# A change to a kernel

A Trainium2 kernel in Tile. Each change is traced through the code before it is run; then its result is given, and at the end why.

## The inputs

From the reference program:

~~~python
D_MODEL = 1024
BATCH = 1
SEQ = 256
DEPTH = 2
N_A = DEPTH // 2
N_B = DEPTH - N_A
N_DENSE = (DEPTH + 1) // 2
N_MOE = DEPTH // 2
CONV_WIDTH = 3
HEAD_DIM = 64
N_HEADS = D_MODEL // (2 * HEAD_DIM)
V_DIM = 2 * HEAD_DIM
D_FF = 256 * ((8 * D_MODEL // 3 + 255) // 256)
N_EXPERTS = 8
TOP_K = 2
D_FF_EXPERT = 7 * D_MODEL // 2
Q_BLOCK = 128
EPS = 1e-6
kernel_name = "yoco_shortconv_diffattn_moe"
_drawn_inputs = setup_inputs
def setup_inputs(seed: int = 0) -> dict:
    key = jax.random.key(seed)
    ks = jax.random.split(key, 24)
    D = D_MODEL
    f32 = jnp.float32
    def nrm(k, shape, scale):
        return jax.random.normal(k, shape, f32) * scale
    def gain(k, shape):
        return 1.0 + 0.02 * jax.random.normal(k, shape, f32)
    kv_width = 2 * N_HEADS * HEAD_DIM + N_HEADS * V_DIM
    return {
        "x": jax.random.normal(ks[0], (BATCH, SEQ, D), f32),
        "ln_mix": gain(ks[1], (DEPTH, D)),
        "ln_ffn": gain(ks[2], (DEPTH, D)),
        "conv_w_in": nrm(ks[3], (N_A, D, 3 * D), D ** -0.5),
        "conv_w": nrm(ks[4], (N_A, CONV_WIDTH, D), CONV_WIDTH ** -0.5),
        "conv_w_out": nrm(ks[5], (N_A, D, D), D ** -0.5),
        "ln_kv": gain(ks[6], (D,)),
        "w_kv": nrm(ks[7], (D, kv_width), D ** -0.5),
        "k_norm": gain(ks[8], (HEAD_DIM,)),
        "attn_w_q": nrm(ks[9], (N_B, D, 2 * N_HEADS * HEAD_DIM), D ** -0.5),
        "q_norm": gain(ks[10], (N_B, HEAD_DIM)),
        "lam_params": nrm(ks[11], (N_B, 4, HEAD_DIM), 0.1),
        "sub_norm": gain(ks[12], (N_B, V_DIM)),
        "attn_w_o": nrm(ks[13], (N_B, N_HEADS * V_DIM, D), (N_HEADS * V_DIM) ** -0.5),
        "ffn_w_gu": nrm(ks[14], (N_DENSE, D, 2 * D_FF), D ** -0.5),
        "ffn_w_down": nrm(ks[15], (N_DENSE, D_FF, D), D_FF ** -0.5),
        "router_w": nrm(ks[16], (N_MOE, D, N_EXPERTS), D ** -0.5),
        "moe_w_gu": nrm(ks[17], (N_MOE, N_EXPERTS, D, 2 * D_FF_EXPERT), D ** -0.5),
        "moe_w_down": nrm(ks[18], (N_MOE, N_EXPERTS, D_FF_EXPERT, D), D_FF_EXPERT ** -0.5),
    }
def setup_inputs(seed=0):
    import zlib
    import numpy as np
    out = dict(_drawn_inputs(seed))
    spreads = {}
    factors = {'ln_kv': 2.851, 'k_norm': 4.676, 'q_norm': 2.86, 'sub_norm': 3.72}
    for name, (base, spread) in spreads.items():
        noise = np.random.default_rng([zlib.crc32(name.encode()), seed]).standard_normal(out[name].shape)
        drawn = base * np.exp(spread * noise) if base else spread * noise
        out[name] = __import__('jax').numpy.asarray(drawn.astype(out[name].dtype))
    for name, factor in factors.items():
        out[name] = (out[name] * factor).astype(out[name].dtype)
    return out
~~~

## The kernel

This version passes the check below. Parts that the changes do not touch are left out, as marked.

~~~python
import math
from contextlib import ExitStack
from functools import partial
import concourse.bass as bass
import concourse.tile as tile
from concourse import mybir
from concourse._compat import with_exitstack
from concourse.masks import make_identity
F32 = mybir.dt.float32
F32R = mybir.dt.float32r
I32 = mybir.dt.int32
AF = mybir.ActivationFunctionType
# ... lines 13 to 15 left out
P = 128
EPS = 1e-6
NEG = -1e30
CUTS = [(0, 512), (512, 512)]
SPLIT, RAW, ROOMS, PAIRS = 4, 5, 7, 5
ORDER = "BBYYYXXXBBXXBYYSSSSXH"
WARM, N_WARM = 14, (0, 2, 2, 4)
GROUP, GROUPS, AT_ONCE = 32, 3, 2
SLOTS = GROUP * GROUPS
TURNS = [0, 5, 1, 2, 6, 3, 4, 7]
LIGHT = 5
CONV = [6, 7, 10, 13]
# ... lines 28 to 40 left out
def trunk(ctx: ExitStack, tc: tile.TileContext, x, ln_mix, ln_ffn, conv_w_in, conv_w, conv_w_out,
# ... lines 42 to 45 left out
    KD = D // P
    NT = x.shape[1] // P
    NE = moe_w_gu.shape[1]
    FE = moe_w_down.shape[2]
    F = ffn_w_down.shape[1]
    PE, ACT, DVE = mybir.EngineType.PE, mybir.EngineType.Activation, mybir.EngineType.DVE
    LAM_INIT = 0.8 - 0.6 * math.exp(-0.3)
    assert NT == 2 and KD == 8
    const = ctx.enter_context(tc.tile_pool(name="const", bufs=1))
    small = ctx.enter_context(tc.tile_pool(name="small", bufs=4))
    psum = ctx.enter_context(tc.tile_pool(name="psum", bufs=4, space=PSUM))
    split = ctx.enter_context(tc.tile_pool(name="split", bufs=SPLIT))
    rawp = ctx.enter_context(tc.tile_pool(name="raw", bufs=RAW))
    hTp = ctx.enter_context(tc.tile_pool(name="hT", bufs=3))
    pairs = ctx.enter_context(tc.tile_pool(name="pairs", bufs=PAIRS))
    rooms = ctx.enter_context(tc.tile_pool(name="rooms", bufs=ROOMS))
    n_ = [0]
    def nm(s):
        n_[0] += 1
        return f"{s}_{n_[0]}"
    def room(*dims, dt=F32, pool=rooms):
        t = pool.tile([P, 2048], F32, tag="raw", name=nm("room"))
        t = t.bitcast(dt) if dt is not F32 else t
        names = "abc"[:len(dims)]
        spec = f"p ({' '.join(names)}) -> p {' '.join(names)}"
        return t[:, :math.prod(dims)].rearrange(spec, **dict(zip(names, dims)))
# ... lines 72 to 84 left out
        for part in src:
# ... lines 86 to 151 left out
    def rows(acc, aT, w, first, last, outer="all", f0=0, at=(), cuts=CUTS):
# ... lines 153 to 189 left out
    ident = const.tile([P, P], F32, tag="ident", name="ident")
    make_identity(nc, ident)
    mhalf = const.tile([P, 16], F32, tag="mhalf", name="mhalf")
# ... lines 193 to 201 left out
    for _ in range(WARM):
# ... lines 203 to 236 left out
    def new_T():
        t = room(2, KD, P, dt=F32R, pool=hTp)
        return t[:, 0], t[:, 1]
    def untransposed(t):
        return t.rearrange("p k n -> p (k n)")
# ... lines 242 to 246 left out
    class Norm:
        def __init__(self):
            self.hT, self.r = {}, {}
        def half(self, t, b, acc=None):
# ... lines 251 to 255 left out
            for k in range(4):
                nc.tensor.transpose(pt[:, k], xs[t][:, (4 * b + k) * P:(4 * b + k + 1) * P], ident)
# ... lines 258 to 261 left out
        def turn(self, t, b, acc=None):
            def run():
                with tc.high_priority():
                    self.half(t, b, acc)
            return run
# ... lines 267 to 271 left out
    N = Norm()
# ... lines 273 to 278 left out
    bT, uT = room(KD, NT * P), room(KD, NT * P)
    z_ = [room(2, KD, P, dt=F32R) for _ in range(NT)]
    zT = [(z[:, 0], z[:, 1]) for z in z_]
    bc_, uz_ = room(2, NT, 512), room(2, NT, 512)
    def in_tile(c0, at=(), v=None):
        ps = [bank("A") for _ in range(NT)]
        cols(ps, N.of, halves(load(col_src(w, c0, 512)) if v is None else v, g_mix0), "t", at)
        return ps
    def to_T(src, dst):
        pt = bank3()
        for k in range(4):
            nc.tensor.transpose(pt[:, k], src[:, k * P:(k + 1) * P], ident)
# ... lines 291 to 293 left out
    def conv(h, t, u):
        def run():
            to_T(u[t], uT[:, 4 * h:4 * h + 4, t * P:(t + 1) * P])
            z = uz_[:, 1, t].rearrange("p (j n) -> p j n", n=P)
            for j in range(4):
                k = 4 * h + j
                nc.scalar.activation(z[:, j], uT[:, k, t * P:(t + 1) * P], AF.Copy, scale=cw[2][:, k:k + 1])
                for i in range(2):
                    c0 = 0 if t else 2 - i
                    nc.vector.scalar_tensor_tensor(z[:, j, c0:], uT[:, k, t * P - 2 + i + c0:(t + 1) * P - 2 + i],
                                                   cw[i][:, k:k + 1], z[:, j, c0:], op0=ALU.mult, op1=ALU.add)
# ... lines 305 to 312 left out
    at = [(CONV[0], N.turn(1, 0)), (CONV[1], N.turn(1, 1)), (CONV[2], N.rms(0)), (CONV[3], N.rms(1))]
    for h in range(2):
        b = scaled(in_tile(h * 512, at, None if h else w_in0), 0)
# ... lines 316 to 323 left out
        for t in range(NT):
            ut = uz_[:, 0, t]
            nc.vector.scalar_tensor_tensor(ut, pv[t], N.r[t], c[t], op0=ALU.mult, op1=ALU.mult)
            u.append(ut)
        at = [(3, conv(h, 0, u)), (6, conv(h, 1, u))]
    late_consts()
    acc = accs()
    rows(acc, zT, halves(load(row_src(conv_w_out[0], 0, 512))), True, False, "hh", 0,
         at=[(2, conv(1, 0, u)), (4, conv(1, 1, u))])
    N = Norm()
    rows(acc, zT, halves(load(row_src(conv_w_out[0], 512, 512))), False, True, "hh", 4,
         at=[(10, N.turn(0, 0, acc)), (12, N.turn(0, 1, acc))])
    def glu_T(a, n, ah, al):
        m = n // P
        pt = bank3()
        for k in range(m):
            nc.tensor.transpose(pt[:, k], a[:, k * P:(k + 1) * P], ident)
# ... lines 341 to 343 left out
    misc = room(2, 1024)
    act_ = room(4, 512)
    aT_ = [room(2, 2, 512, dt=F32R) for _ in range(2)]
    groups = [(f, min(512, F - f)) for f in range(0, F, 512)]
    groups.insert(1, groups.pop())
    pend = None
    for gi, (f, n) in enumerate(groups):
        pg = [bank() for _ in range(NT)]
        v = halves(load(col_src(ffn_w_gu[0], f, n)), g_ffn0)
        if gi == 0:
            cols(pg, N.of, v, "t", [(1, N.turn(1, 0, acc)), (3, N.turn(1, 1, acc)), (8, N.rms(0)),
# ... lines 355 to 359 left out
        for t in range(NT):
            a = act_[:, 2 * (gi % 2) + t]
            nc.scalar.activation(a[:, :n], pg[t][:, :n], AF.Silu, scale=N.r[t])
            act.append(a)
        pu = [bank() for _ in range(NT)]
# ... lines 365 to 369 left out
        def turn_act(n=n, act=act, aT=aT, gi=gi):
            for t in range(NT):
                aT.append(glu_T(act[t], n, aT_[gi % 2][:, t, 0], aT_[gi % 2][:, t, 1]))
        if pend:
            rows(acc, pend[0], halves(load(row_src(ffn_w_down[0], pend[1], pend[2]))), gi == 1, False,
                 at=[(4, turn_act)])
# ... lines 376 to 379 left out
    rows(acc, pend[0], halves(load(row_src(ffn_w_down[0], pend[1], pend[2]))), False, True, "hh",
         at=[(10, N2.turn(0, 0, acc)), (12, N2.turn(0, 1, acc))])
    N = N2
    places[:] = [[in_split] * 4]
    local = ctx.enter_context(tc.tile_pool(name="local", bufs=2, reuse_waits="tile"))
    misc = room(2, 1024)
    heads = [room(2, 4, NT * P, dt=F32R) for _ in range(3)]
    weights = [None, room(4, 2, NT * P)]
    probs = [None, room(2, 8, P, dt=F32R)]
    values = [room(4, 512, dt=F32R, pool=pairs) for _ in range(2)]
    weights[0] = misc[:, 1].rearrange("p (h c n) -> p h c n", h=4, c=2)
    probs[0] = room(2, 4, P, dt=F32R)
    sq_ = [0]
    mask = local.tile([P, 512], F32, tag="ah", name="mask", bufs=1)[:, :2 * P]
    nc.gpsimd.memset(mask, 0.0)
    nc.gpsimd.affine_select(mask[:, P:], mask[:, P:], pattern=[[-1, P]], compare_op=ALU.is_ge,
                            fill=NEG, base=0, channel_multiplier=1)
    class Normed:
        def __init__(self, ps, groups, width, pre):
            self.ps, self.groups, self.width = ps, groups, width
# ... lines 400 to 402 left out
            ss = small.tile([P, 8], F32, tag="gss", name=nm("gss"))[:, :groups]
            nc.vector.tensor_reduce(ss, sq.rearrange("p (g w) -> p g w", w=width), axis=AX.X, op=ALU.add)
            self.r = rstd_of(ss, groups, 1.0 / width, pre)
        def scale(self):
            g, w = self.groups, self.width
            self.kn = local.tile([P, 512], F32, tag="act", name=nm("kn"), bufs=3)
            nc.vector.tensor_tensor(self.kn.rearrange("p (g w) -> p g w", w=w),
                                    self.ps.rearrange("p (g w) -> p g w", w=w),
                                    self.r[:, :, None].to_broadcast([P, g, w]), op=ALU.mult)
        def turn(self, g, hi, lo):
            pt = bank3()
            for k in range(4):
                nc.tensor.transpose(pt[:, k], self.kn[:, k * P:(k + 1) * P], ident)
            evac_by(hi, lo, pt, g)
    class Heads:
        def __init__(self, ps, g, room):
            self.ps, self.g, self.n = ps, g, {}
            self.h, self.l = room[:, 0], room[:, 1]
        def norm(self, t):
            def run():
                self.n[t] = Normed(self.ps[t], 8, 64, N.r[t].to_broadcast([P, 8]))
# ... lines 424 to 426 left out
        def turn(self, t):
            s = slice(t * P, (t + 1) * P)
            return lambda: self.n[t].turn(self.g, self.h[:, :, s], self.l[:, :, s])
    def value(ps, t, room):
        return lambda: evac_by(room[:, 2 * t], room[:, 2 * t + 1], ps[t], N.r[t])
    class Softmax:
# ... lines 433 to 436 left out
        def scores(self, h0, n):
            q, k, nk = self.q, self.k, self.nk
            qs = slice(self.t * P, (self.t + 1) * P)
            def run():
                ps = [bank(), bank()]
                for h in range(h0, h0 + n):
                    for c in range(2):
                        d = slice(c * 64, c * 64 + 64)
                        mm3(ps[c][:, (h - h0) * nk:(h - h0 + 1) * nk], q.h[d, h, qs], q.l[d, h, qs],
                            k.h[d, h, :nk], k.l[d, h, :nk], True, True)
                for h in range(h0, h0 + n):
                    for c in range(2):
                        s = weights[self.t][:, h, c]
                        nc.vector.tensor_tensor_reduce(
                            out=s, in0=ps[c][:, (h - h0) * nk:(h - h0 + 1) * nk], in1=mask[:, 2 * P - nk:],
                            scale=1.0, scalar=-3.0e38, op0=ALU.add, op1=ALU.max,
# ... lines 453 to 470 left out
        def combine(self):
# ... lines 472 to 475 left out
            nc.gpsimd.tensor_tensor(p0, p0, p1, op=ALU.add)
        def turn(self):
            n = self.t + 1
            self.ph, self.pl = probs[self.t][:, 0], probs[self.t][:, 1]
            for b in range(n):
                pt = bank3()
                for j in range(4):
                    h, kb = divmod(4 * b + j, n)
                    nc.tensor.transpose(pt[:, j], self.sm[h, 0][:, kb * P:(kb + 1) * P], ident)
                evac(self.ph[:, 4 * b:4 * b + 4], self.pl[:, 4 * b:4 * b + 4], pt)
    mixed = {}
    def mix(sm, v, i):
        def run():
            n = sm.t + 1
            po = bank()
            for h in range(4):
                s = slice(h * P, (h + 1) * P)
# ... lines 493 to 500 left out
    def out_T(i, t):
        return lambda: mixed[i, t].turn(g_o, oT[t][0][:, 4 * i:4 * i + 4], oT[t][1][:, 4 * i:4 * i + 4])
# ... lines 503 to 505 left out
    ps_ = [[bank("A") for _ in range(NT)] for _ in src]
# ... lines 507 to 511 left out
    oT = [new_T() for _ in range(NT)]
    def part(i, j, f):
        return lambda: w_[i][j][f]()
    events = (
        N.turn(1, 0, acc), N.turn(1, 1, acc), N.rms(0), N.rms(1),
        k0.norm(0), k0.norm(1), k0.scale(0), k0.turn(0), k0.scale(1), k0.turn(1),
        q0.norm(0), q0.norm(1), q0.scale(0), q0.turn(0), q0.scale(1), q0.turn(1),
        s00.scores(0, 4), s00.join, s00.combine, s01.scores(0, 2), s01.scores(2, 2), s01.join, s01.combine,
        s00.turn, s01.turn,
        k1.norm(0), k1.norm(1), k1.scale(0), k1.turn(0), k1.scale(1), k1.turn(1),
        q1.norm(0), q1.norm(1), q1.scale(0), q1.turn(0), q1.scale(1), q1.turn(1),
        s10.scores(0, 4), s10.join, s10.combine, s11.scores(0, 2), s11.scores(2, 2), s11.join, s11.combine,
        s10.turn, s11.turn,
# ... lines 525 to 527 left out
        *(part(i, j, f) for i in range(1, 8) for j in range(4) for f in (1, 2)))
    events = list(zip(ATTENTION, events))
    def at(i):
        n = {8: 16, 10: 16}.get(i, 1)
        return [((math.floor(p) - 16 * i) // n, f) for p, f in sorted(events, key=lambda e: e[0])
                if 16 * i <= p < 16 * i + 16]
    def of_(i):
# ... lines 535 to 544 stand in the diff
        src = w.rearrange("(k p) (two n) -> two k p n", p=P, two=2)[up][:, :, f:f + n]
        return [[(slice(0, n), src[k])] for k in range(KD)]
    def down_rooms(w, f, n, apart=False):
        how = "(r p i) n -> r p i n" if n == 2048 else "(r i p) n -> r p i n"
        src = w[f:f + n].rearrange(how, p=P, i=2)
        if apart:
            return [[(slice(i * D, i * D + D), src[r][:, i]) for i in range(2)] for r in range(n // 256)]
        return [[(None, src[r])] for r in range(n // 256)]
    def load_room(parts):
        r = new_room()
        for c, src in parts:
            nc.sync.dma_start(by_rows(r) if c is None else r[:, c], src)
        return r
    def in_order(experts_, last=False):
        late_ = []
        for j, (gu, down) in enumerate(experts_):
            for f, n in chunks:
                m = len(late_) // 2
                yield from gate_up_rooms(gu, f, n, 0)
                yield from late_[:m]
                yield from gate_up_rooms(gu, f, n, 1)
                yield from late_[m:]
                late_ = down_rooms(down, f, n, last and j == NE - 1 and f + n == FE)
        yield from late_
    numbers = {}
    def weights_of(e):
# ... lines 571 to 584 stand in the diff
    info = [small.tile([P, 2], F32, tag=f"info{t}", name=f"info{t}", bufs=1) for t in range(NT)]
    for t in range(NT):
        nc.gpsimd.iota(info[t][:, :1], pattern=[[1, 1]], base=t * P + 1, channel_multiplier=1,
                       allow_small_or_imprecise_dtypes=True)
    dram = ctx.enter_context(tc.tile_pool(name="dram", bufs=1, space=bass.MemoryType.DRAM))
# ... lines 590 to 599 stand in the diff
                            base=-1, channel_multiplier=0)
    hh = [untransposed(i) for i in new_T()]
# ... lines 602 to 607 stand in the diff
        def __init__(self, t):
            self.t, self.xg = t, {}
            self.hf = hf[t].rearrange("p (k n) -> p k n", n=P)
            self.ss = small.tile([P, 2], F32, tag="ss2", name=nm("ss"))
        def residual(self, b):
            residual(acc2, self.t, b)
            if b:
                nc.sync.dma_start(before[self.t * P:self.t * P + P], xs[self.t])
        def gain(self, b):
            s = slice(b * 512, b * 512 + 512)
            self.xg[b] = local.tile([P, 512], F32, tag="act", name=nm("xg"), bufs=3)
            nc.vector.tensor_mul(self.xg[b], xs[self.t][:, s], g_row[b])
        def high(self, b):
            s = slice(b * 512, b * 512 + 512)
            nc.scalar.activation(hh[self.t][:, s], self.xg[b], AF.Copy)
        def low(self, b):
            s = slice(b * 512, b * 512 + 512)
            nc.vector.tensor_sub(hl[self.t][:, s], self.xg[b], hh[self.t][:, s].bitcast(F32))
        def turn(self, b):
            self.pt = bank3()
            for k in range(4):
                nc.tensor.transpose(self.pt[:, k], xs[self.t][:, (4 * b + k) * P:(4 * b + k + 1) * P], ident)
        def turned(self, b):
            nc.scalar.activation(self.hf[:, 4 * b:4 * b + 4], self.pt, AF.Copy)
        def rms(self):
# ... lines 633 to 635 left out
            nc.gpsimd.tensor_tensor(self.ss[:, 0:1], self.ss[:, 0:1], self.ss[:, 1:2], op=ALU.add)
# ... lines 637 to 643 left out
        def choose(self):
            self.lg = pl = small.tile([P, NE], F32, tag="lg", name=nm("lg"))
            nc.vector.tensor_copy(pl, self.pl[:, :NE])
            other = pl[:, None, :].to_broadcast([P, NE, NE])
            own = pl[:, :, None].to_broadcast([P, NE, NE])
# ... lines 649 to 651 left out
            nc.vector.tensor_tensor(eq, other, own, op=ALU.is_equal)
# ... lines 653 to 655 left out
            nc.vector.tensor_reduce(rank, gt, axis=AX.X, op=ALU.add)
            self.sel = local.tile([P, NE], F32, tag=f"sel{self.t}", name=nm("sel"), bufs=1)
            nc.vector.tensor_scalar(self.sel, rank, 2.0, None, op0=ALU.is_lt)
        def place(self):
            pp = bank()
            for t in range(self.t + 1):
                nc.tensor.matmul(pp[:, :NE], tri if t == self.t else ones, way[t].sel, start=t == 0, stop=t == self.t)
            self.pp = pp
# ... lines 664 to 669 stand in the diff
            nc.vector.tensor_reduce(mx, self.lg, axis=AX.X, op=ALU.max, negate=True)
            self.e = small.tile([P, NE], F32, tag="e", name=nm("e"))
            nc.scalar.activation(self.e, self.lg, AF.Exp, bias=mx)
        def gated(self):
            e = self.e
            nc.vector.tensor_mul(e, e, self.sel)
            es = small.tile([P, 1], F32, tag="es", name=nm("es"))
# ... lines 677 to 683 stand in the diff
            self.oh, self.ps = [], {}
            self.xe = xe_[0]
            xe_.append(xe_.pop(0))
        def one_hot(self, t):
            o = local.tile([P, P], F32R, tag="oh", name=nm("oh"))
            nc.vector.tensor_scalar(o, iota[:, :P], self.pos[t], None, op0=ALU.is_equal)
            self.oh.append(o)
        def products(self, b, t):
# ... lines 692 to 694 left out
                self.ps[b] = ps[:, :n * SLOTS].rearrange("p (j s) -> p j s", s=SLOTS)
            for j in range(n):
                for i, part in enumerate((hh[t], hl[t])):
                    nc.tensor.matmul(self.ps[b][:, j], part[:, (b + j) * P:(b + j + 1) * P], self.oh[t][:, :SLOTS],
                                     start=t + i + j == 0, stop=t == NT - 1 and i == 1 and j == n - 1)
        def out(self, b):
            if b // self.n % 2:
# ... lines 702 to 712 stand in the diff
            self.own = small.tile([P, 1], F32, tag="own", name=nm("own"))
            nc.vector.tensor_copy(self.own, pb[:, n:n + 1])
            nc.scalar.activation(self.way, pb[:, :NT * P], AF.Copy)
        def factors(self, pb):
            for g in range(GROUPS):
                nc.tensor.matmul(pb[:, g:g + 1], every[:, g], self.own, start=True, stop=True)
            self.r = small.tile([P, GROUPS], F32, tag="re", name=nm("re"))
            nc.vector.tensor_copy(self.r, pb[:, :GROUPS])
    class Fetch:
        r = None
        def __init__(self, pos, groups):
            self.pos, self.groups = pos, groups
            self.xe = xe_[0]
            xe_.append(xe_.pop(0))
        def one_hot(self):
            self.oh = []
            for t in range(NT):
                o = local.tile([P, P], F32, tag="oh", name=nm("oh"))
                nc.vector.tensor_scalar(o, iota[:, :P], self.pos[t], None, op0=ALU.is_equal)
                self.oh.append(o)
        def numbers(self):
            pb = misc_[0]
            n = 2
            for t in range(NT):
# ... lines 737 to 745 stand in the diff
            nc.vector.tensor_copy(got[:, :n], pb[:, :n])
            self.got, self.mine = got, got[:, 2:3] if n == 3 else got[:, :1]
            number = small.tile([P, 1], I32, tag="tokens", name=nm("tokens"))
            nc.vector.tensor_scalar(number, got[:, :1], -1.0, 0.0, op0=ALU.add, op1=ALU.max)
            m = self.groups * GROUP
            nc.gpsimd.indirect_dma_start(out=rows_[:m], out_offset=None, in_=before[:, :],
                                         in_offset=bass.IndirectOffsetOnAxis(ap=number[:m, :1], axis=0))
        def scale(self):
            self.way = local.tile([P, NT * P], F32R, tag="back", name=nm("back"))
            nc.vector.tensor_scalar(self.way, iota, self.mine, None, op0=ALU.is_equal)
            m = self.groups * GROUP
            nc.scalar.activation(rows_[:m], rows_[:m], AF.Copy, scale=self.got[:m, 1:2])
        def turn(self, b):
            pt = misc_[b].rearrange("p (k n) -> p k n", n=P)
            for k in range(4):
                nc.tensor.transpose(pt[:, k], rows_[:, (4 * b + k) * P:(4 * b + k + 1) * P], ident)
            for k in range(4):
                dst, g = self.xe[:, 4 * b + k], g_ffn1[:, 4 * b + k:4 * b + k + 1]
                if k % 2:
                    nc.vector.tensor_scalar(dst, pt[:, k, :SLOTS], g, None, op0=ALU.mult)
                else:
                    nc.scalar.activation(dst, pt[:, k, :SLOTS], AF.Copy, scale=g)
        def first_steps(self):
            return [self.one_hot, self.numbers]
        def last_steps(self):
            return [lambda: (self.scale(), self.turn(0)), lambda: self.turn(1)]
    def pos_of(e):
        return [posm[:, t, e:e + 1] for t in range(NT)]
    xe_ = [keep[:, i * KD * SLOTS:(i + 1) * KD * SLOTS].rearrange("p (k s) -> p k s", s=SLOTS) for i in range(2)]
    every = keep[:, 2 * KD * SLOTS:2 * KD * SLOTS + GROUPS * P].rearrange("p (g n) -> p g n", n=P)
    twice = keep[:, 15 * P:]
    acc2 = accs()
    with tc.manual_schedule(engines={PE, ACT, DVE}):
        W0, W1 = way
        g0 = Gather(pos_of(0), at_once=AT_ONCE)
# ... lines 781 to 783 left out
        for i in range(6):
            cols(ps_[i], N.of, of_(i), "t", at(i))
        fetch(2)
        g_row = [local.tile([P, 512], F32, tag="a" + i, name=nm("g_row"), bufs=1) for i in "hl"]
# ... lines 788 to 790 left out
        fetch(12)
        rows(acc2, oT, of_(6), True, False, "hk", 0, at(6))
        def warm(n):
            pw = bank()
            for _ in range(3 if n == 0 else 0):
                nc.tensor.transpose(pw[:, :P], ident, ident)
            for _ in range(n):
                nc.tensor.matmul(pw, hh[0][:, :P], hh[0][:, :512], start=True, stop=True)
        events += sorted(zip(ROUTE, (
            *(partial(f, b) for w in way for f in (w.residual, w.gain, w.high, w.low, w.turn, w.turned, w.products)
              for b in range(2)),
            *(f for w in way for f in (w.rms, w.choose, w.place, w.placed, w.gates, w.gated)),
            *(partial(g0.one_hot, t) for t in range(NT)),
            *(partial(g0.products, b, t) for t in range(NT) for b in range(0, KD, AT_ONCE)),
            *(partial(g0.out, b) for b in range(0, KD, AT_ONCE)),
# ... lines 806 to 811 stand in the diff
    acc_ = [bank("B") for _ in range(GROUPS)]
    for g in range(GROUPS):
        nc.gpsimd.tensor_copy(every[:, g].rearrange("p (j s) -> p j s", s=GROUP),
                              ident[:, None, g * GROUP:(g + 1) * GROUP].to_broadcast([P, P // GROUP, GROUP]))
    aT_e = [local.tile([P, 512], F32, tag="a" + i, name=nm("a" + i), bufs=1) for i in "hlm"]
    H = P // 2
# ... lines 818 to 823 stand in the diff
        def wide(self, n, rooms_of, at=()):
            h = n // 4
            for k in range(KD):
                r = rooms_of()
                run_at(at, k)
                for g in self.groups:
                    x = self.xe[:, k, g * GROUP:(g + 1) * GROUP]
                    for j in range(4):
                        nc.tensor.matmul(gu_[g][32 * j:32 * j + 32, :h], x, r[:, j * h:j * h + h],
                                         start=k == 0, stop=k == KD - 1)
        def gated(self, n):
            h = n // 4
            self.s = []
            for g in self.groups:
                s = local.tile([P, 512], F32, tag="act", name=nm("act"), bufs=3)
                r = self.gather.r
                nc.scalar.activation(s[:, :h], gu_[g][:, :h], AF.Silu, scale=1.0 if r is None else r[:, g:g + 1])
                self.s.append(s)
        def act(self, n):
            h = n // 4
            for g, s in enumerate(self.s):
                r = self.gather.r
                if r is None:
                    nc.vector.tensor_mul(s[:, :h], gu_[g][:, :h], s[:, :h])
                else:
                    nc.vector.scalar_tensor_tensor(s[:, :h], gu_[g][:, :h], r[:, g:g + 1], s[:, :h],
                                                   op0=ALU.mult, op1=ALU.mult)
        def turn(self, n):
            h = n // 4
            for g in reversed(self.groups):
                ps = (misc_ + gu_[2:])[g]
                for c in range(h // P):
                    of = slice(c // 2 * 2 * P + c % 2, (c // 2 + 1) * 2 * P, 2) if n == 2048 else slice(c * P, c * P + P)
                    nc.tensor.transpose(ps[:, c * P:(c + 1) * P], self.s[g][:, of], ident)
                if g == 1:
                    nc.vector.tensor_copy(aT_e[g][:, :h], ps[:, :h])
                else:
                    nc.scalar.activation(aT_e[g][:, :h], ps[:, :h], AF.Copy)
        def block(self, n, g, i):
            j, c = divmod(i, n // 4 // P)
            return aT_e[g][:, c * P + j * GROUP:c * P + (j + 1) * GROUP]
        def down_last(self, n, rooms_of):
            m = n // P
            for i in range(m):
                if i % 2 == 0:
                    r = rooms_of()
                for h in range(2):
                    for g in self.groups:
                        j = 2 * h + (i + g) % 2
                        c = i % 2 * D + h * 512
# ... lines 874 to 880 stand in the diff
                nc.vector.tensor_copy(y[H:, c], acc_[1][H * h:H * h + H])
            for h in range(2):
                c = slice(h * 512, h * 512 + 512)
                for t in range(NT):
                    po = (misc_ + gu_)[2 * h + t]
                    nc.tensor.matmul(po, self.gather.way.bitcast(F32)[:, t * P:(t + 1) * P], y[:, c], start=True, stop=True)
                    nc.vector.scalar_tensor_tensor(xs[t][:, c], po, self.gates[t], xs[t][:, c], op0=ALU.mult, op1=ALU.add)
                store(h * 512, 512)
        def down(self, n, part, rooms_of, first=False, last=False):
            for i in part:
                r = rooms_of()
                for g in self.groups:
                    for j in range(4):
                        c = j % 2 * D + j // 2 * 512
                        nc.tensor.matmul(acc_[g][32 * j:32 * j + 32], self.block(n, g, 2 * i + j % 2), r[:, c:c + 512],
# ... lines 896 to 904 stand in the diff
                    evac(yh[s, c], yl[s, c], ps)
                return
            for g in self.groups:
                to = y_[g * GROUP:(g + 1) * GROUP, c]
                nc.scalar.activation(to, acc_[g][64 * h:64 * h + 32], AF.Copy)
                nc.vector.tensor_add(to, acc_[g][64 * h + 32:64 * h + 64], to)
            evac(yh[:, c], yl[:, c], y_[:, c])
# ... lines 912 to 927 stand in the diff
            n = chunks[i][1]
            at = {0: [], 1: []}
            if i == 0:
                ex[e] = Expert(slots.pop(e), gates(e), groups_of(e))
# ... lines 932 to 938 stand in the diff
                if i == (1 if e == 0 else 0):
                    at[0 if e == 0 else 1] += nxt.first_steps()
                if i == 1:
                    at[1] += nxt.last_steps()
                    slots[e + 1] = nxt
            def behind(half):
                if pend:
                    pe, pi = pend
                    m = chunks[pi][1] // 256
                    part = range(half * (m // 2), (half + 1) * (m // 2))
                    ex[pe].down(chunks[pi][1], part, rooms_of, pi == 0, half == 1 and pi == len(chunks) - 1)
            x = ex[e]
            x.wide(n, rooms_of, [(2 + j, f) for j, f in enumerate(at[0])])
            x.gated(n)
            behind(0)
            if late and pend is None:
                late()
            x.wide(n, rooms_of, [(2 + j, f) for j, f in enumerate(at[1])])
            x.act(n)
            behind(1)
            x.turn(n)
            if pend and i == 0:
                x = ex.pop(pend[0])
                x.take(0)
                x.take(1)
                later = [partial(x.add, h, t) for h in range(2) for t in range(NT)]
            pend = e, i
        x, n = ex.pop(pend[0]), chunks[-1][1]
        if late:
            x.down_last(n, rooms_of)
            x.take_last()
            return
        x.down(n, range(n // 256), rooms_of, False, True)
        for h in range(2):
            x.take(h)
            for t in range(NT):
                x.add(h, t)
    slots = {}
    most_i = small.tile([P, 1], I32, tag="mosti", name="most_i", bufs=1)
    number_i = small.tile([P, NE], I32, tag="numberi", name="number_i", bufs=1)
    room_for = small.tile([P, NE], F32, tag="roomfor", name="room_for", bufs=1)
    by_turn = [small.tile([P, 2, NE], F32, tag=f"byturn{t}", name=f"by_turn{t}", bufs=1) for t in range(NT)]
    def late():
        pc = misc_[0]
        for t in range(NT):
            nc.tensor.matmul(pc[:, :NE], ones, way[t].sel, start=t == 0, stop=t == NT - 1)
# ... lines 985 to 989 left out
        other = key[:, None, :].to_broadcast([P, NE, NE])
        own = key[:, :, None].to_broadcast([P, NE, NE])
# ... lines 992 to 994 left out
        nc.vector.tensor_tensor(eq, other, own, op=ALU.is_equal)
# ... lines 996 to 998 left out
        nc.vector.tensor_reduce(rank, gt, axis=AX.X, op=ALU.add)
        light = small.tile([P, NE], F32, tag="light", name="light", bufs=1)
        nc.vector.tensor_scalar(light, rank, LIGHT - 0.5, float(GROUP), op0=ALU.is_gt, op1=ALU.mult)
        nc.vector.tensor_scalar(room_for, light, -1.0, float(SLOTS), op0=ALU.mult, op1=ALU.add)
        nc.vector.tensor_add(cnt, cnt, light)
        most = small.tile([P, 1], F32, tag="most", name="most", bufs=1)
        nc.vector.tensor_reduce(most, cnt, axis=AX.X, op=ALU.max)
        nc.vector.tensor_copy(most_i, most)
        whose = small.tile([P, NE, NE], F32, tag="whose", name="whose", bufs=1)
        for i, r in enumerate(TURNS):
            nc.vector.tensor_scalar(whose[:, i], rank, float(r), None, op0=ALU.is_equal)
        def in_turn(to, of):
            p = small.tile([P, NE, NE], F32, tag="gt", name=nm("gt"), bufs=2)
            nc.vector.tensor_tensor(p, whose, of[:, None, :].to_broadcast([P, NE, NE]), op=ALU.mult)
            nc.vector.tensor_reduce(to, p, axis=AX.X, op=ALU.add)
        number = small.tile([P, NE], F32, tag="number", name="number", bufs=1)
        in_turn(number, iota[:, :NE])
        nc.vector.tensor_scalar(number, number, -1.0, None, op0=ALU.add)
        nc.vector.tensor_copy(number_i, number)
        for t in range(NT):
            in_turn(by_turn[t][:, 0], posm[:, t])
# ... lines 1020 to 1028 stand in the diff
            ctr = small.tile([P, 1], F32, tag="ctr", name=nm("ctr"), bufs=1)
            nc.vector.memset(ctr, 1.0)
            with tc.For_i(0, NE, 1) as i:
                me = small.tile([P, NE], F32, tag="me", name=nm("me"), bufs=1)
                nc.vector.tensor_scalar(me, iota[:, :NE], ctr, None, op0=ALU.is_equal)
                nc.vector.tensor_scalar(ctr, ctr, 1.0, None, op0=ALU.add)
                after = small.tile([P, NT, NE], F32, tag="after", name=nm("after"), bufs=1)
                nc.vector.scalar_tensor_tensor(after, posm, -float(more), room_for[:, None, :].to_broadcast([P, NT, NE]),
                                               op0=ALU.add, op1=ALU.subtract)
                pg_ = small.tile([P, 2, NT, NE], F32, tag="pg", name=nm("pg_"), bufs=1)
                for j, src in enumerate((after, gate)):
                    nc.vector.tensor_tensor(pg_[:, j], src, me[:, None, :].to_broadcast([P, NT, NE]), op=ALU.mult)
                one = small.tile([P, 2, NT], F32, tag="one", name=nm("one"), bufs=1)
                nc.vector.tensor_reduce(one, pg_, axis=AX.X, op=ALU.add)
                gu, down = (w[0, bass.ds(i, 1)].rearrange("o d n -> (o d) n") for w in (moe_w_gu, moe_w_down))
                todo = list(in_order([(gu, down)]))
                slots = {}
                slots[-1] = Fetch([one[:, 0, t:t + 1] for t in range(NT)], GROUPS)
# ... lines 1047 to 1053 stand in the diff
        'moe_w_down']
_OUTS = [((1, 256, 1024), 'float32')]
def kernel(**inputs):
    import numpy as _np
    import concourse.bacc as _bacc
    import concourse.tile as _tile
    from concourse import mybir as _mybir
# ... lines 1061 to 1063 left out
    for name in _INS:
        a = _np.ascontiguousarray(inputs[name])
        arrays[f"in_{name}_dram"] = a
        args.append(nc.dram_tensor(f"in_{name}_dram", a.shape, _mybir.dt.from_np(a.dtype), kind="ExternalInput").ap())
    for i, (shape, dtype) in enumerate(_OUTS):
        dt = _mybir.dt.from_np(_np.dtype(dtype))
        args.append(nc.dram_tensor(f"out_{i}_dram", shape, dt, kind="ExternalOutput").ap())
# ... lines 1071 to 1075 left out
~~~

## The check

Each version is built for the chip and then run in the instruction-level simulator with its race detector on. The run must end, and the outputs must be finite and agree with the reference within bounds. A version can fail by a data race, a semaphore race, a deadlock, NaN or inf, wrong values, a read of memory that it has not written, or a refusal by the build. The simulator fills memory that was never written with NaN and refuses most reads of bytes that still belong to an earlier tile. Tile gives a tile its slot at its first write; tiles of one tag take their slots in the order in which the code first writes them, while other ready work may be reordered; a deadlock over slots is found when the kernel is built.

## Change 1, to the kernel above

~~~diff
--- before.py
+++ after.py
@@ -535,10 +535,13 @@
         return [p for q in w_[i] for p in q[0]]
     chunks = [(f, min(2048, FE - f)) for f in range(0, FE, 2048)]
     ring, ahead = [0], []
+    ring_ = []
     def new_room():
-        i = ORDER[ring[0] % len(ORDER)]
+        if len(ring_) < len(ORDER):
+            i = ORDER[len(ring_)]
+            ring_.append(room(2048, pool={"X": rooms, "Y": pairs, "B": rawp, "S": split, "H": hTp}[i]))
         ring[0] += 1
-        return room(2048, pool={"X": rooms, "Y": pairs, "B": rawp, "S": split, "H": hTp}[i])
+        return ring_[(ring[0] - 1) % len(ORDER)]
     def by_rows(t):
         return t.rearrange("p (i n) -> p i n", i=2)
     def gate_up_rooms(w, f, n, up):
@@ -571,14 +574,12 @@
         if e == 0:
             return moe_w_gu[0, 0], moe_w_down[0, 0]
         return tuple(w[0, bass.ds(numbers[e], 1)].rearrange("o d n -> (o d) n") for w in (moe_w_gu, moe_w_down))
-    srcs = in_order((weights_of(e) for e in range(NE)), True)
+    def all_rooms():
+        return in_order((weights_of(e) for e in range(NE)), True)
+    srcs = all_rooms()
     def fetch(n):
         for _ in range(n):
             ahead.append(load_room(next(srcs)))
-    def next_room():
-        if not ahead:
-            fetch(1)
-        return ahead.pop(0)
     iota = local.tile([P, NT * P], F32, tag="iota", name="iota", bufs=1)
     nc.gpsimd.iota(iota, pattern=[[1, NT * P]], base=1, channel_multiplier=0,
                    allow_small_or_imprecise_dtypes=True)
@@ -590,10 +591,6 @@
     before = dram.tile([NT * P, D], F32, name="before")
     ones = local.tile([P, P], F32, tag="ones", name="ones", bufs=1)
     nc.gpsimd.memset(ones, 1.0)
-    keep = room(2, 1024).rearrange("p a b -> p (a b)")
-    tri = keep[:, 15 * P:]
-    nc.gpsimd.affine_select(tri, ones, pattern=[[1, P]], compare_op=ALU.is_ge, fill=0.0, base=-1,
-                            channel_multiplier=-1)
     lower = local.tile([P, NE, NE], F32, tag="lower", name="lower", bufs=1)
     nc.gpsimd.memset(lower, 1.0)
     nc.gpsimd.affine_select(lower, lower, pattern=[[1, NE], [-1, NE]], compare_op=ALU.is_ge, fill=0.0,
@@ -602,6 +599,10 @@
     hl = room(NT, D, dt=F32R)
     hl = [hl[:, t] for t in range(NT)]
     hf = [untransposed(i).bitcast(F32) for i in new_T()]
+    keep = room(2, 1024).rearrange("p a b -> p (a b)")
+    tri = keep[:, 15 * P:]
+    nc.gpsimd.affine_select(tri, ones, pattern=[[1, P]], compare_op=ALU.is_ge, fill=0.0, base=-1,
+                            channel_multiplier=-1)
     posm = local.tile([P, NT, NE], F32, tag="posm", name="posm", bufs=1)
     gate = local.tile([P, NT, NE], F32, tag="gate", name="gate", bufs=1)
     class Route:
@@ -664,6 +665,9 @@
         def placed(self):
             pp = self.pp
             nc.vector.scalar_tensor_tensor(posm[:, self.t], pp[:, :NE], 1.0, self.sel, op0=ALU.add, op1=ALU.mult)
+            if self.t == NT - 1:
+                last = slice(P - 32, P)
+                nc.vector.tensor_tensor(first_i[last], pp[last, :1], self.sel[last, :1], op=ALU.add)
         def gates(self):
             nc.vector.tensor_scalar(self.lg, self.lg, self.rstd, None, op0=ALU.mult)
             mx = small.tile([P, 1], F32, tag="lmx", name=nm("lmx"))
@@ -677,7 +681,12 @@
             nc.vector.tensor_reduce(es, e, axis=AX.X, op=ALU.add)
             nc.vector.reciprocal(es, es)
             nc.vector.tensor_scalar(gate[:, self.t], e, es, None, op0=ALU.mult)
+    first_i = small.tile([P, 1], I32, tag="firsti", name="first_i", bufs=1)
     way = [Route(t) for t in range(NT)]
+    def twice_of(oh):
+        nc.vector.tensor_copy(twice.rearrange("p (g i s) -> p g i s", g=2, i=2),
+                              oh[:, :P // 2].rearrange("p (g s) -> p g s", g=2)[:, :, None, :]
+                              .to_broadcast([P, 2, 2, GROUP]))
     class Gather:
         def __init__(self, pos, banks=None, at_once=4):
             self.pos, self.banks, self.n = pos, banks, at_once
@@ -702,11 +711,17 @@
                 nc.vector.tensor_copy(self.xe[:, b:b + self.n], self.ps[b])
             else:
                 nc.scalar.activation(self.xe[:, b:b + self.n], self.ps[b], AF.Copy)
+        def turn(self, pb, t, groups):
+            o = local.tile([P, P], F32, tag="oh", name=nm("oh"))
+            nc.vector.tensor_scalar(o, iota[:, :P], self.pos[t], None, op0=ALU.is_equal)
+            self.oh[t] = o
+            if groups < GROUPS:
+                twice_of(o)
+                o = twice
+            nc.tensor.transpose(pb[:, t * P:(t + 1) * P], o, ident)
         def back(self, pb):
             self.way = local.tile([P, NT * P], F32R, tag="back", name=nm("back"))
-            oh = [o.bitcast(F32) for o in self.oh]
-            for t in range(NT):
-                nc.tensor.transpose(pb[:, t * P:(t + 1) * P], oh[t], ident)
+            oh = self.oh
             n = NT * P
             for t in range(NT):
                 nc.tensor.matmul(pb[:, n:n + 1], oh[t], way[t].rstd, start=t == 0, stop=t == NT - 1)
@@ -737,9 +752,7 @@
                 nc.tensor.matmul(pb[:, :n], self.oh[t], info[t], start=t == 0, stop=t == NT - 1)
             if self.groups < GROUPS:
                 for t in range(NT):
-                    nc.vector.tensor_copy(twice.rearrange("p (g i s) -> p g i s", g=2, i=2),
-                                          self.oh[t][:, :H].rearrange("p (g s) -> p g s", g=2)[:, :, None, :]
-                                          .to_broadcast([P, 2, 2, GROUP]))
+                    twice_of(self.oh[t])
                     nc.tensor.matmul(pb[:, 2:3], twice, info[t][:, :1], start=t == 0, stop=t == NT - 1)
                 n = 3
             got = small.tile([P, 4], F32, tag="got", name=nm("got"))
@@ -806,6 +819,7 @@
             *(partial(warm, n) for n in N_WARM))),
             key=lambda e: e[0])
         rows(acc2, oT, of_(7), False, True, "kh", 4, at(7))
+        fetch(4)
         run_at(at(8), 0)
     gu_ = [bank("A") for _ in range(GROUPS)]
     misc_ = [bank("A"), bank("B")]
@@ -818,6 +832,7 @@
     y_, rows_ = (untransposed(t).bitcast(F32) for t in new_T())
     nc.gpsimd.memset(y_[SLOTS:], 0.0)
     nc.gpsimd.memset(rows_[SLOTS:], 0.0)
+    parts_ = [untransposed(i) for i in new_T()]
     class Expert:
         def __init__(self, gather, gates, groups):
             self.gather, self.xe, self.gates, self.groups = gather, gather.xe, gates, range(groups)
@@ -874,7 +889,7 @@
                         nc.tensor.matmul(acc_[g][32 * j:32 * j + 32], self.block(n, g, i), r[:, c:c + 512],
                                          start=False, stop=i >= m - 2)
         def take_last(self):
-            y = untransposed(new_T()[0]).bitcast(F32)
+            y = rows_
             for h in range(2):
                 c = slice(h * 512, h * 512 + 512)
                 nc.scalar.activation(y[:H, c], acc_[0][H * h:H * h + H], AF.Copy)
@@ -896,9 +911,7 @@
                                          start=first and i == 0, stop=last and i == part[-1])
         def take(self, h):
             c = slice(h * 512, h * 512 + 512)
-            if h == 0:
-                self.y = [untransposed(i) for i in new_T()]
-            yh, yl = self.y
+            yh, yl = parts_
             if len(self.groups) < GROUPS:
                 for g in self.groups:
                     s, ps = slice(H * g, H * g + H), acc_[g][H * h:H * h + H]
@@ -912,16 +925,14 @@
         def add(self, h, t):
             po = misc_[t]
             s = slice(h * 512, h * 512 + 512)
-            for i, part in enumerate(self.y):
+            for i, part in enumerate(parts_):
                 nc.tensor.matmul(po, self.gather.way[:, t * P:(t + 1) * P], part[:, s], start=i == 0, stop=i == 1)
             nc.vector.scalar_tensor_tensor(xs[t][:, s], po, self.gates[t], xs[t][:, s], op0=ALU.mult, op1=ALU.add)
     def store(c=0, n=D):
         for t in range(NT):
             queue = nc.scalar if t and c + n == D else nc.sync
             queue.dma_start(out[0, t * P:(t + 1) * P, c:c + n], xs[t][:, c:c + n])
-    def groups_of(e):
-        return GROUPS if e < 0 or TURNS[e] < LIGHT else GROUPS - 1
-    def experts(todo, slots, rooms_of, gates, late=None):
+    def experts(todo, slots, rooms_of, gates, groups_of, late=None):
         seq = [(e, i) for e in todo for i in range(len(chunks))]
         pend, later, ex = None, [], {}
         for e, i in seq:
@@ -932,7 +943,8 @@
             else:
                 at[0] += later
             if e == 0 and i == 0:
-                at[0] += [lambda: None, lambda: g0.back(misc_[1]), lambda: None, lambda: g0.factors(misc_[0])]
+                at[0] += [*(partial(g0.turn, misc_[1], t, groups_of(0)) for t in range(NT)), lambda: g0.back(misc_[1]),
+                          lambda: None, lambda: g0.factors(misc_[0])]
             if 0 <= e < NE - 1:
                 if i == 0:
                     nxt = Fetch([by_turn[t][:, 0, e + 1:e + 2] for t in range(NT)], groups_of(e + 1))
@@ -1020,9 +1032,34 @@
             in_turn(by_turn[t][:, 1], gate[:, t])
         for e in range(1, NE):
             numbers[e] = nc.values_load(number_i[:1, e:e + 1], engines=(mybir.EngineType.SP,), min_val=0, max_val=NE - 1)
+    fetch(len(ORDER) - len(ahead))
     with tc.manual_schedule(engines={PE, ACT, DVE}):
-        slots[0] = g0
-        experts(range(NE), slots, next_room, lambda e: [by_turn[t][:, 1, e:e + 1] for t in range(NT)], late)
+        for b in misc_ + acc_ + gu_:
+            nc.tensor.matmul(b[:, :1], ident, mhalf[:, :1], start=True, stop=True)
+        for t in aT_e:
+            nc.vector.memset(t[:, :1], 0.0)
+    for t in parts_:
+        nc.gpsimd.tensor_copy(t[:, :1], mhalf[:, :1])
+    for t in (most_i, number_i):
+        nc.gpsimd.memset(t, 0)
+    for t in (room_for, *by_turn):
+        nc.gpsimd.memset(t, 0.0)
+    given, there = list(ahead), (ring[0], list(xe_))
+    def program(groups):
+        ring[0], xe_[:] = there
+        ahead, srcs = list(given), all_rooms()
+        for _ in given:
+            next(srcs)
+        def next_room():
+            return ahead.pop(0) if ahead else load_room(next(srcs))
+        with tc.manual_schedule(engines={PE, ACT, DVE}):
+            experts(range(NE), {0: g0}, next_room, lambda e: [by_turn[t][:, 1, e:e + 1] for t in range(NT)],
+                    lambda e: groups if e == 0 else GROUPS if TURNS[e] < LIGHT else GROUPS - 1, late)
+    n_first = nc.values_load(first_i[P - 1:, :1], min_val=0, max_val=NT * P)
+    with tc.If(n_first <= (GROUPS - 1) * GROUP) as fits:
+        program(GROUPS - 1)
+    with fits.Else():
+        program(GROUPS)
     n_most = nc.values_load(most_i[:1, :1], min_val=0, max_val=NT * P)
     with tc.If(n_most > SLOTS):
         for more in range(0, NT * P - (GROUPS - 1) * GROUP, SLOTS):
@@ -1047,7 +1084,7 @@
                 for step in slots[-1].first_steps() + slots[-1].last_steps():
                     step()
                 experts([-1], slots, lambda: load_room(todo.pop(0)),
-                        lambda e: [one[:, 1, t:t + 1] for t in range(NT)])
+                        lambda e: [one[:, 1, t:t + 1] for t in range(NT)], lambda e: GROUPS)
         store()
 _INS = ['x', 'ln_mix', 'ln_ffn', 'conv_w_in', 'conv_w', 'conv_w_out', 'ln_kv', 'w_kv', 'k_norm', 'attn_w_q',
         'q_norm', 'lam_params', 'sub_norm', 'attn_w_o', 'ffn_w_gu', 'ffn_w_down', 'router_w', 'moe_w_gu',
~~~

### Trace

1. The diff, hunk by hunk.
 - `new_room` keeps up to 21 persistent rooms in `ring_` and returns them in rotation.
 - `all_rooms` can rebuild the source generator; the outer `next_room` goes.
 - `keep`/`tri` are created after `hf` (pool `rooms`).
 - `placed` adds a DVE write of `first_i[96:128]` from PSUM `pp` and `sel`.
 - `first_i` and `twice_of` are new; `Gather.turn` rebuilds a one-hot (tag `oh`) and transposes it into `misc_[1]`; `back` loses its transposes.
 - `Fetch.numbers` calls `twice_of`. `fetch(4)` comes after the last `rows`.
 - `parts_` is one hT room and replaces `self.y`; `take_last` uses `rows_`.
 - `experts` takes `groups_of`; `g0.turn` is queued for both t.
 - The ring is filled, 8 banks, `aT_e`, `parts_` and the small tiles are touched, and `program(2)` or `program(3)` runs under If/Else on `n_first`. The overflow call gets `lambda e: GROUPS`.

2. Room count. ORDER `BBYYYXXXBBXXBYYSSSSXH` holds B 5, Y 5, X 6, S 4, H 1, which is 21. The pools are raw 5, pairs 5, rooms 7, split 4, hT 3. Permanent holders are B 5/5, Y 5/5, S 4/4, X 6 plus `keep` for 7/7, and H 1 plus `y_`/`rows_` plus `parts_` for 3/3. Every slot is held for ever, so a single later `room()` or `new_T()` would deadlock. `take_last` now says `y = rows_`, `take` says `yh, yl = parts_`, and the overflow loop reaches `load_room`, which draws on `ring_`. No printed call remains after the fill.

3. Can the last ring rooms get slots? Printed fetches give 2 + 12 = 14, then `fetch(4)` makes 18 (indices 14 to 17: Y,S,S,S), then three more: S, X, H. X at index 19 is the eighth tenant of `rooms` after `keep`, five X and `hl`, so it waits for `hl`. The last read of `hl` is in `products`, whose events precede the final fill. H and `parts_` need `oT`, `hh` and `hf` gone: `oT` ends with `of_(7)`, `hf` with routing, and `hh` with products and warm matmuls. All precede the fill in code, so no cycle appears.

4. Does `fetch(4)` block SP ahead of something it waits for? `at(8)` may hold `residual`, whose `before` store is also on `nc.sync`. The Y and S slots come free from attention values and split weights, consumed by the end of the rows call above `fetch(4)`. They do not need the events of `at(8)`. Fetches in left-out lines 781-783 and 788-790, if any, cannot be counted here.

5. Moving `keep`. The gpsimd write of `tri` still stands before the manual schedule in which `hl`, heads and the first five ring X rooms are first written. Nothing between the old and new positions writes a `rooms` tile (`hl = room(...)` only names one), so the first-write order is unchanged.

6. `first_i`. For t=1, `pp` sums `ones` over tile 0 and `tri` over tile 1; `tri[k,p]` is 1 for p>k. Row 127 therefore holds the count for expert 0 before the last token, and adding `sel[127,0]` gives the total, at most 256. Output starts at partition 96, with one PSUM and one SBUF input, both at 96. Only one tensor input is in PSUM, which the Trainium skill's PSUM page allows. The int32 result lies in SBUF; `first_i[P - 1:, :1]` is inside the written rows.

7. Two-group layout for expert 0. With count ≤ 64, slots 0..63 suffice. `twice` puts slot 32g+s at columns 64g+32i+s. `take` copies `acc_[g][64h:64h+64]` to rows 64g..64g+63, whose 32-row blocks are j%2 = i. These match. `self.oh[t] = o` is set before `o = twice`, so `back` computes `own` on plain slots, which `every` expects.

8. Is `twice` overwritten too early for t=1? The order is copy, transpose, copy, transpose on one buffer; the tracked read-before-write makes the second copy wait. `twice` covers columns 1920..2047; `xe_` ends at 1536 and `every` at 1920. It overlaps `tri`, whose last reader is `place`, before the branches.

9. Timing in the first `wide`: turns at k=2 and 3, `back` at 4, an empty step at 5, `factors` at 6. k reaches 7, and `gated` reads `gather.r` afterwards. `back`'s matmuls into column 256 use start on t=0, clearing bits but not the transposed data. `late()` then reuses `misc_[0]` after `factors` copied from it.

10. Tag `oh`, two buffers. The old F32R one-hots are last read by products. Each branch writes two new ones, and `back` reads them before expert 1's `Fetch` asks for two. The Else branch replaces both entries of `self.oh`, so no tile of the first branch is read there.

11. Python state over two traces. `there` holds ring 21 and the `xe_` order; both are restored. `given` has 21 rooms, and 21 sources are skipped. Expert 0 yields 16 for chunk 0, then 8+4+8+4, so all 21 are expert 0's and `weights_of(1)` is untouched. Expert 0 totals 46 rooms; the 47th calls `weights_of(1)`, after `late()` set `numbers`. Room 22 lands in `ring_[0]`, first consumed at k=0, so the overwrite waits for past reads only. Chip contents at branch entry equal `given` for either branch.

12. Tiles shared by both branches and the overflow block. 3+2+3 banks make 8, and each gets a one-column matmul. `aT_e`, `parts_`, `most_i`, `number_i`, `room_for` and `by_turn` are also written outside. The `aT_e` memset waits for `g_row` on tags `ah`/`al`, whose readers (`gain`) are done. `xs`, `posm`, `gate` and `sel` were written before. Bank touches wait for `pp`, `acc2` and product readers, all earlier.

13. Is any one-column tile read beyond what was written? `parts_` in the two-group case: g=0,1 cover rows 0..127 and both h cover the columns. With three groups, `y_` rows 0..95 are written and 96..127 are zero. Both are whole.

14. `rows_` in `take_last`. It overwrites the zero rows 96..127 with finite sums. A later overflow `Fetch.turn` transposes them but copies only `:SLOTS`, so those columns are dropped. Earlier fetch reads of `rows_` are ordered by tile tracking.

15. Capacity. `room_for` gives the first turn 96 and n_most > 96 triggers overflow; two groups are chosen only at count ≤ 64, so no expert 0 token is lost. The key that makes expert 0 rank 0 is in left-out lines and is untouched.

16. Weighing. No fault was reached. The riskiest access is the full ring with zero spare rooms across an If/Else; `y = rows_` and `yh, yl = parts_` close it. What remains is the builder's handling of a manual schedule and single-buffer tags in both branches, which no printed line contradicts. The forecast is a pass.

Verdict before the run: it passes the check (chance of passing: 77 in 100).

### Result

The version passed the check. It also gave the right result on a Trainium2 chip.

## Why change 1 passed

A near version deadlocked:

~~~text
DeadlockException: Deadlock detected!
Tile room_522_4117 (needed by I-4118, InstDMACopy from kernel.py::556) is waiting for a slot of tag 'raw' of pool 'raw' (bufs=5); all of that tag's slots are held by room_417_3305, room_418_3307, room_427_3325, room_428_3327, room_431_3333.
Tile room_524_4137 (needed by I-4138, InstDMACopy from kernel.py::556) is waiting for a slot of tag 'raw' of pool 'pairs' (bufs=5); all of that tag's slots are held by room_421_3313, room_422_3315, room_423_3317, room_432_3335, room_459_3598.
[cut]
~~~

From that version to this one:

~~~diff
--- before.py
+++ after.py
@@ -536,8 +536,11 @@
     chunks = [(f, min(2048, FE - f)) for f in range(0, FE, 2048)]
     ring, ahead = [0], []
+    ring_ = []
     def new_room():
-        i = ORDER[ring[0] % len(ORDER)]
+        if len(ring_) < len(ORDER):
+            i = ORDER[len(ring_)]
+            ring_.append(room(2048, pool={"X": rooms, "Y": pairs, "B": rawp, "S": split, "H": hTp}[i]))
         ring[0] += 1
-        return room(2048, pool={"X": rooms, "Y": pairs, "B": rawp, "S": split, "H": hTp}[i])
+        return ring_[(ring[0] - 1) % len(ORDER)]
     def by_rows(t):
         return t.rearrange("p (i n) -> p i n", i=2)
@@ -710,12 +713,14 @@
                 nc.scalar.activation(self.xe[:, b:b + self.n], self.ps[b], AF.Copy)
         def turn(self, pb, t, groups):
-            oh = self.oh[t].bitcast(F32)
+            o = local.tile([P, P], F32, tag="oh", name=nm("oh"))
+            nc.vector.tensor_scalar(o, iota[:, :P], self.pos[t], None, op0=ALU.is_equal)
+            self.oh[t] = o
             if groups < GROUPS:
-                twice_of(oh)
-                oh = twice
-            nc.tensor.transpose(pb[:, t * P:(t + 1) * P], oh, ident)
+                twice_of(o)
+                o = twice
+            nc.tensor.transpose(pb[:, t * P:(t + 1) * P], o, ident)
         def back(self, pb):
             self.way = local.tile([P, NT * P], F32R, tag="back", name=nm("back"))
-            oh = [o.bitcast(F32) for o in self.oh]
+            oh = self.oh
             n = NT * P
             for t in range(NT):
@@ -828,4 +833,5 @@
     nc.gpsimd.memset(y_[SLOTS:], 0.0)
     nc.gpsimd.memset(rows_[SLOTS:], 0.0)
+    parts_ = [untransposed(i) for i in new_T()]
     class Expert:
         def __init__(self, gather, gates, groups):
@@ -884,5 +890,5 @@
                                          start=False, stop=i >= m - 2)
         def take_last(self):
-            y = untransposed(new_T()[0]).bitcast(F32)
+            y = rows_
             for h in range(2):
                 c = slice(h * 512, h * 512 + 512)
@@ -906,7 +912,5 @@
         def take(self, h):
             c = slice(h * 512, h * 512 + 512)
-            if h == 0:
-                self.y = [untransposed(i) for i in new_T()]
-            yh, yl = self.y
+            yh, yl = parts_
             if len(self.groups) < GROUPS:
                 for g in self.groups:
@@ -922,5 +926,5 @@
             po = misc_[t]
             s = slice(h * 512, h * 512 + 512)
-            for i, part in enumerate(self.y):
+            for i, part in enumerate(parts_):
                 nc.tensor.matmul(po, self.gather.way[:, t * P:(t + 1) * P], part[:, s], start=i == 0, stop=i == 1)
             nc.vector.scalar_tensor_tensor(xs[t][:, s], po, self.gates[t], xs[t][:, s], op0=ALU.mult, op1=ALU.add)
@@ -1029,7 +1033,19 @@
         for e in range(1, NE):
             numbers[e] = nc.values_load(number_i[:1, e:e + 1], engines=(mybir.EngineType.SP,), min_val=0, max_val=NE - 1)
+    fetch(len(ORDER) - len(ahead))
+    with tc.manual_schedule(engines={PE, ACT, DVE}):
+        for b in misc_ + acc_ + gu_:
+            nc.tensor.matmul(b[:, :1], ident, mhalf[:, :1], start=True, stop=True)
+        for t in aT_e:
+            nc.vector.memset(t[:, :1], 0.0)
+    for t in parts_:
+        nc.gpsimd.tensor_copy(t[:, :1], mhalf[:, :1])
+    for t in (most_i, number_i):
+        nc.gpsimd.memset(t, 0)
+    for t in (room_for, *by_turn):
+        nc.gpsimd.memset(t, 0.0)
     given, there = list(ahead), (ring[0], list(xe_))
     def program(groups):
-        ring[0], xe_[:] = there[0], there[1]
+        ring[0], xe_[:] = there
         ahead, srcs = list(given), all_rooms()
         for _ in given:
~~~

The easiest break is slots across `tc.If(...)`/`Else`. Both traces of `program` read the rooms in `given`. A tile is released only after all its accessors, so the first branch cannot free rooms that the Else branch also reads.

The near version's `new_room` ended in `return room(2048, pool=...)`, so each branch asked for fresh tiles. In its message `room_522_4117` waits on pool `raw`, held by five rooms. Likely these are the five B rooms among the 18 already fetched (ORDER places 0, 1, 8, 9, 12). The five holders of `pairs` match the Y places 2, 3, 4, 13, 14.

Here `return ring_[(ring[0] - 1) % len(ORDER)]` reuses 21 tiles. `fetch(len(ORDER) - len(ahead))` gives them all slots before the `If`, so no branch requests a room. `parts_` and `y = rows_` do the same for `new_T()`. `self.oh[t] = o` keeps the Else branch off the old one-hots. What the last three changes, or the touches of banks and small tiles, would cost if absent is not run; the message is cut.

The deciding rule, release after all accessors, comes from Tile's description; the message shows the held slots.

The trace in hindsight. The forecast was right. Step 2 decided it: 5+5+6+4+1 = 21 rooms, every slot held, no printed later request. It never said why fresh rooms fail, namely that the rooms in `given` are written before the `If` and read inside it; step 10 saw this only for the one-hots. Step 16 credits `y = rows_` and `yh, yl = parts_` and omits `ring_` itself, the line tied to the message.

Step 11 is false at "the 47th calls `weights_of(1)`". The generator yields 16+8+4+8+4 = 40, then holds expert 0's last 6 down rooms back and asks for the next expert, so the 41st request calls it. `late()` has still run by then.

Step 4 rested partly on left-out lines, step 15 on the left-out key. The result settles the doubt about slots and both branches.

To carry over. When code is traced into both arms of an `If`/`Else`, list each tile written before it that either arm reads, and check that neither arm needs that tile's slot for a new one. Python state reset between the arms does not release slots.
